# A change to a kernel

A Trainium2 kernel in raw Bass. Each change is traced through the code before it is run; then its result is given, and at the end why.

## The inputs

From the reference program:

~~~python
D_MODEL = 1024
BATCH = 1
SEQ = 256
DEPTH = 2
D_FF = 2816
N_EVEN = (DEPTH + 1) // 2
N_ODD = DEPTH // 2
N_ADA = 9
EPS = 1e-6
NEG_INF = -1e30
Q_BLOCK = 128
CONV_WIDTH = 512
CONV_GROUPS = 8
CONV_TAPS = 3
MLA_HEADS = 8
MLA_NOPE = 64
MLA_ROPE = 32
MLA_V = 64
Q_LORA = 256
KV_LORA = 128
ROPE_THETA = 10000.0
HY_IN = 3 * CONV_WIDTH + Q_LORA + KV_LORA + MLA_ROPE
HY_MIX = CONV_WIDTH + MLA_HEADS * MLA_V
NSA_HEADS = 16
NSA_KV_HEADS = 2
NSA_GROUP = NSA_HEADS // NSA_KV_HEADS
NSA_DK = 64
CMP_BLOCK = 32
CMP_STRIDE = 16
CMP_HID = 128
SLC_BLOCK = 64
N_SEL = 8
WINDOW = 512
FORCE_SCORE = 1e4
NSA_KV_W = 2 * NSA_KV_HEADS * NSA_DK
NSA_IN = NSA_HEADS * NSA_DK + 3 * NSA_KV_W + 3 * NSA_HEADS
N_MIXERS = 2
CONV_WIDTH_2 = 31
N_HEADS = 8
HEAD_DIM = 64
QK_WIDTH = N_HEADS * 2 * HEAD_DIM
V_WIDTH = N_HEADS * 2 * HEAD_DIM
RMS_EPS = 1e-6
SUBLN_EPS = 1e-5
LN_EPS = 1e-5
N_CONV_LAYERS = (DEPTH + 1) // 2
N_ATTN_LAYERS = DEPTH // 2
_drawn_inputs = setup_inputs
def setup_inputs(seed=0):
    out = dict(first_inputs(seed))
    for name, value in second_inputs(seed + 1).items():
        if name != "x":
            out[name + "_2"] = value
    return out
def setup_inputs(seed=0):
    import zlib
    import numpy as np
    out = dict(_drawn_inputs(seed))
    spreads = {}
    factors = {'norm_g': 3.615,
     'hy_q_norm': 8.0,
     'hy_kv_norm': 8.0,
     'nsa_cmp_pe': 21.264,
     'nsa_gate_b': 23.262,
     'attn_lambda_q1_2': 6.694,
     'attn_lambda_q2_2': 3.944,
     'conv_b_pw1_2': 2.667,
     'conv_ln_b_2': 2.809}
    for name, (base, spread) in spreads.items():
        noise = np.random.default_rng([zlib.crc32(name.encode()), seed]).standard_normal(out[name].shape)
        drawn = base * np.exp(spread * noise) if base else spread * noise
        out[name] = __import__('jax').numpy.asarray(drawn.astype(out[name].dtype))
    for name, factor in factors.items():
        out[name] = (out[name] * factor).astype(out[name].dtype)
    return out
~~~

## The kernel

This version passes the check below. Parts that the changes do not touch are left out, as marked.

~~~python
import math
from contextlib import ExitStack
from itertools import groupby
import numpy as np
import concourse.bass as bass
from concourse import mybir
F32 = mybir.dt.float32
F32R = mybir.dt.float32r
BF16 = mybir.dt.bfloat16
I32 = mybir.dt.int32
ALU = mybir.AluOpType
ACT = mybir.ActivationFunctionType
AXX = mybir.AxisListType.X
P = 128
# ... lines 15 to 17 left out
KD = D // P
# ... lines 19 to 21 left out
SLAB = 2048
# ... lines 23 to 25 left out
PAIR = 4
NPAIR = 2 * NADA * KD // PAIR
# ... lines 28 to 31 left out
def inv_freq():
    half = 16
    return (np.float32(10000.0) ** (-np.arange(half, dtype=np.float32) / np.float32(half))).astype(np.float32)
# ... lines 35 to 66 left out
    def take(self, name, n=1):
        v = self.get(name, 0)
        self[name] = v + n
        return v
def program(nc, x_in, pos_in, vec_in, con_in, ada_in, stream_in, out):
    ctx = ExitStack()
    with ctx:
# ... lines 74 to 77 left out
        def sem(name):
            return ctx.enter_context(nc.semaphore(name))
        raw = [sb(f"raw{s}", [P, SLAB]) for s in range(3)]
        hi = [sb(f"hi{s}", [P, SLAB], F32R) for s in range(3)]
        lo = [sb(f"lo{s}", [P, SLAB], F32R) for s in range(3)]
        ada_raw = sb("ada_raw", [P, 2, 2 * SLAB])
        ada_acc = sb("ada_acc", [P, PAIR * P])
# ... lines 85 to 99 left out
        cact = sb("cact", [P, 8])
        mod = sb("mod", [P, 2 * NADA * KD])
        gain = sb("gain", [P, KD])
        gate = sb("gate", [P, KD])
        gate_bias = sb("gate_bias", [P, KD])
        eps_ = sb("eps", [P, 2])
        ident = sb("ident", [P, P])
        ones = {n: sb(f"ones{n}", [P, P]) for n in (1024, 256, 128)}
        one = sb("one", [P, 2])
        ident_b = sb("ident_b", [P, P], BF16)
        causal_b = sb("causal_b", [P, P], BF16)
        dist_b = sb("dist_b", [P, TT, T], BF16)
        cmp_b = sb("cmp_b", [P, TT, NCMP], BF16)
        slope_b = sb("slope_b", [P, 8, P], BF16)
        zero_b = sb("zero_b", [P, 512], BF16)
        small = sb("small", [P, 208])
        hid = sb("hid", [P, 2 * NCMP])
        hid4 = sb("hid4", [P, 2, 4 * NCMP])
        qT = sb("qT", [P, KD, T])
        kT = sb("kT", [P, KD, T])
        vt = sb("vt", [P, TT, D])
        ot = sb("ot", [P, TT, D])
        pr = sb("pr", [P, 3, 2 * T])
        pT = sb("pT", [P, 2, 2 * T])
        nmax = sb("nmax", [P, 4, 4])
        sums = sb("sums", [P, 3, 8])
        nsums = sb("nsums", [P, 2, 12])
        rec = sb("rec", [P, 12])
        gates = sb("gates", [P, TT, 48])
        head_sq = sb("head_sq", [P, 2, 4])
        ratio = sb("ratio", [P, 2, 2])
        Y = ps("Y", [P, KD, T])
        AB = ps("AB", [P, 2, 512])
        M = ps("M", [P, 512])
        N = ps("N", [P, 512])
        x_loaded = sem("x_loaded")
        vec_loaded = sem("vec_loaded")
        con_loaded = sem("con_loaded")
        pos_loaded = sem("pos_loaded")
        raw_in = [sem(f"raw_in{s}") for s in range(3)]
        hi_done = [sem(f"hi_done{s}") for s in range(3)]
        lo_done = [sem(f"lo_done{s}") for s in range(3)]
        used = [sem(f"used{s}") for s in range(3)]
        ada_in_ = [sem(f"ada_in{s}") for s in range(3)]
# ... lines 144 to 149 stand in the diff
        x_new = sem("x_new")
        sq_ready = sem("sq_ready")
        pair_ready = sem("pair_ready")
        y_ready = sem("y_ready")
        stat_ready = sem("stat_ready")
        root_ready = sem("root_ready")
        rstd_ready = sem("rstd_ready")
        u_ready = sem("u_ready")
        gate_set = sem("gate_set")
        lo_half = sem("lo_half")
        hh_ready = sem("hh_ready")
        h_ready = sem("h_ready")
        silu_done = sem("silu_done")
        gf_done = sem("gf_done")
        ghi_done = sem("ghi_done")
        glo_done = sem("glo_done")
        gf_scaled = sem("gf_scaled")
        dve_link = sem("dve_link")
        act_link = sem("act_link")
        stored = sem("stored")
        rope_in = sem("rope_in")
        rope_ready = sem("rope_ready")
        res_ready = sem("res_ready")
        read_act = sem("read_act")
        read_dve = sem("read_dve")
        u_copied = sem("u_copied")
        cu_done = sem("cu_done")
        yc_done = sem("yc_done")
        lat_u = sem("lat_u")
        lat_hi = sem("lat_hi")
        lat_ready = sem("lat_ready")
        kr_sum = sem("kr_sum")
        kr_ready = sem("kr_ready")
        yc_hi = sem("yc_hi")
        yc_split = sem("yc_split")
        s_ready = sem("s_ready")
        m_ready = sem("m_ready")
        p_ready = sem("p_ready")
        t_ready = sem("t_ready")
        pt_ready = sem("pt_ready")
        pv_done = sem("pv_done")
# ... lines 191 to 219 left out
        def v(name, i=0, n=1, rows=slice(None)):
# ... lines 221 to 257 left out
        WIDE = P
        def ada_chunks(buf):
            if buf < 2:
                w = ada_raw[:, buf, :].rearrange("p (k n) -> p k n", k=KD)
                return [w[:, k, :] for k in range(KD)]
            return [t[:, 2 * k:2 * k + 2, :].rearrange("p a b -> p (a b)") for t in
                    (kT[:, :, :], vt[:, :, :].rearrange("p a (b t) -> p (a b) t", t=T)) for k in range(KD // 2)]
        def first_bank(q):
            return [y_bank(2), AB[:, 0, :], AB[:, 1, :], y_bank(3)][q]
# ... lines 267 to 277 left out
        cu = ada_raw[:, 1, 0:4 * (T + 2)].rearrange("p (k t) -> p k t", k=4)
        kz = ada_raw[:, 0, :].rearrange("p (h m t) -> p h m t", h=8, m=2)
        upad = ada_raw[:, 0, 0:KD * (T + 30)].rearrange("p (k t) -> p k t", k=KD)
# ... lines 281 to 340 left out
        def step_slots(j):
            return [((j + r) % 3, (j + r) // 3 - 1) for r in range(3)]
        DEFERRED = (6, 8, 9, 11)
        def pre_gain(n):
            l, j = divmod(n - 6, 3)
            return v("mix_pre", l * KD, KD) if j == 1 else v("ffn_pre", (2 * l + j // 2) * KD, KD)
        def y_bank(b):
            return Y[:, 2 * b:2 * b + 2, :].rearrange("p k t -> p (k t)")
        ysq = kT
        def result_bank(eng, c, n, b):
            last = c["slab"] - c["ahead"] - 1
            if n % 3 == 1:
                j = last - 3 + b
                eng.wait_ge(used[j % 3], j // 3 + 1)
            elif b < 3:
                eng.wait_ge(y_ready, 3 * (n // 3 * 2 + n % 3 // 2) + b + 1)
            else:
                eng.wait_ge(used[last % 3], last // 3 + 1)
        @block.sync
        def _(sp):
            c = Count()
            def load(slot, slab, n):
                if not isinstance(n, int) or n:
                    sp.wait_ge(lo_done[slot], n)
                sp.dma_start(raw[slot][:, :], stream_in[bass.ds(slab, 1), :, :].rearrange("a p n -> (a p) n")
                             ).then_inc(raw_in[slot], 16)
            def next_slab():
                j = c.take("slab")
                load(j % 3, j, j // 3)
            def load_ada(buf, q, done):
                if done is not None:
                    sp.wait_ge(ada_mac, done)
                sp.dma_start(ada_raw[:, buf, :], ada_in[bass.ds(q, 1), :, :].rearrange("a p n -> (a p) n")
                             ).then_inc(ada_in_[buf], 16)
            def begin():
                sp.dma_start(vec[:, :], vec_in).then_inc(vec_loaded, 16)
                load_ada(0, 0, None)
                for n, to in enumerate((kT[:, :, :].rearrange("p k t -> p (k t)"),
                                        vt[:, :, :].rearrange("p a b -> p (a b)"))):
                    sp.dma_start(to, ada_in[1, :, n * SLAB:(n + 1) * SLAB]).then_inc(ada_in_[2], 16)
# ... lines 381 to 390 stand in the diff
                    next_slab()
                    next_slab()
                next_slab()
                if f == 0:
                    sp.wait_ge(ada_first, ADA_BEGIN)
                j0 = c.take("slab", 3 * NSTEP - 3) - 1
                (sa, na), (sb_, nb), (sw, nw) = step_slots(j0)
                def step(i, ada, a):
                    load(sb_, i * 3 + (j0 - 2), i + nb)
                    load(sw, i * 3 + (j0 - 1), i + nw)
                    if a:
                        load(sa, i * 3 + j0, i + (na + 1))
                    if ada:
                        load_ada(0, i + (q0 - 1), i * KD + KD * (q0 - 1 - ADA_PE))
                for flags, run in groupby(range(1, NSTEP), lambda i: (i <= n_ada, i < NSTEP - 1)):
                    run = list(run)
                    with sp.Fori(run[0], run[-1] + 1) as i:
                        step(i, *flags)
                c["slab"] -= 1
                next_slab()
            def mixer(order):
                base = c["slab"]
                for o in order:
                    j = c.take("slab")
                    load(j % 3, base + o, j // 3)
            def hybrid():
                base = c["slab"]
                def some(order):
                    for o in order:
                        j = c.take("slab")
                        load(j % 3, base + o, j // 3)
                some(HY_SLABS[0:3])
                load_ada(0, ADA_MIX[0], KD * (ADA_MIX[0] - ADA_PE))
                some(HY_SLABS[3:9])
                load_ada(0, ADA_MIX[1], KD * (ADA_MIX[1] - ADA_PE))
                some(HY_SLABS[9:14])
            def end():
                for k in range(0, KD, 2):
                    sp.wait_ge(x_new, c["x_new"] - KD + k + 2)
                    sp.dma_start(out[:, k:k + 2, :], x[:, k:k + 2, :]).then_inc(stored, 16)
                sp.wait_ge(stored, 16 * KD // 2)
            steps = {"begin": begin, "ffn": ffn, "hybrid": hybrid, "nsa": lambda: mixer(NSA_SLABS),
                     "conformer": lambda: mixer(range(12)), "diff": lambda: mixer(DIFF_SLABS), "end": end,
                     "add": lambda n: c.take("x_new", KD), "final": lambda: c.take("x_new", KD)}
            for kind, *a in plan:
                if kind in steps:
                    steps[kind](*a)
        @block.tensor
        def _(pe):
            c = Count()
            def slab():
                j = c.take("slab")
                pe.wait_ge(lo_done[j % 3], j // 3 + 1)
                return hi[j % 3], lo[j % 3], used[j % 3]
            def cols(q):
                pe.wait_ge(ada_mac, q * KD + KD * (1 - ADA_PE))
                for j in range(PAIR):
                    mm = nc.tensor.matmul(M[:, j * WIDE:(j + 1) * WIDE], ada_acc[:, j * P:(j + 1) * P],
                                          one[:, 0:1].to_broadcast([P, WIDE]), start=True, stop=True)
                mm.then_inc(ada_cols, 1)
            def keep_warm(n):
                for _ in range(n):
                    nc.tensor.matmul(AB[:, 1, :], zero_b[:, 0:P], zero_b[:, :], start=True, stop=True)
            def begin():
                def acc_cols(q, n, acc):
                    pe.wait_ge(ada_mac, n * KD)
                    for j in range(PAIR):
# ... lines 458 to 468 stand in the diff
                                                  start=(k == 0), stop=(k == KD - 1))
                    mm.then_inc(ada_first, 1)
                pe.wait_ge(const_ready, 1)
                pe.wait_ge(act_ready, 1)
                pe.wait_ge(ada_in_[0], 16)
                keep_warm(10)
                pe.wait_ge(ada_in_[2], 32)
                matvec(1, 2)
                acc_cols(0, 1, ada_acc)
# ... lines 478 to 485 stand in the diff
                    for t in range(TT):
                        mm = nc.tensor.matmul(M[:, t * WIDE:(t + 1) * WIDE], sq[:, t * P:(t + 1) * P], ones_[:, 0:WIDE],
                                              start=(i == 0 and t == 0), stop=(i == len(parts) - 1),
                                              skip_group_check=True)
                mm.then_inc(stat_ready, 1)
            def spread(fill=None):
                if fill:
                    keep_warm(fill[0])
                pe.wait_ge(root_ready, TT * c.take("stat") + TT)
                for t in range(TT):
                    mm = nc.tensor.matmul(N[:, t * P:(t + 1) * P], root[:, t:t + 1].to_broadcast([P, P]),
                                          ident[:, :], start=True, stop=True)
                mm.then_inc(rstd_ready, 1)
                if fill:
                    keep_warm(fill[1])
            def stat(n_chunks, ones_, base=0):
                s0 = c.take("sq", n_chunks)
                sums([(sq_ready, s0 + k + 1, hf[:, base + k, :]) for k in range(n_chunks)], ones_)
                spread()
            def tree_sums(sq):
                s0, p0 = c.take("sq", KD), c.take("pair", 3)
                sums([(sq_ready, s0 + 5, sq[:, 4, :]), (sq_ready, s0 + 6, sq[:, 5, :]),
                      (pair_ready, p0 + 3, sq[:, 0, :]), (sq_ready, s0 + 7, sq[:, 6, :]),
                      (sq_ready, s0 + 8, sq[:, 7, :])], ones[1024])
            def stat_tree(sq):
                tree_sums(sq)
                spread(fill=(4, 5))
            def norm(n):
                if n in DEFERRED:
                    c.take("sq", KD)
                elif n >= 6:
                    stat(KD, ones[1024])
                elif n:
                    stat_tree(hf)
                c.take("h", KD)
            def wait_h(k):
                pe.wait_ge(h_ready, c["h"] - KD + k + 1)
            def up(ab, slot, between=None):
                for cc in range(2):
                    if cc and between:
                        between()
# ... lines 527 to 531 left out
            def by_chunk(banks):
                js = [c.take("slab") for _ in banks]
                half = c.take("half") + 1
                for k in range(KD):
                    wait_h(k)
                    for i, (j, bank) in enumerate(zip(js, banks)):
                        s_ = j % 3
                        if i == 1 and k == 0:
                            pe.wait_ge(lo_half, half)
                        elif k == (0, KD // 2)[i]:
                            pe.wait_ge(lo_done[s_], j // 3 + 1)
                        for cc in range(2):
                            at = k * 2 * P + cc * P
                            mm = mm3(bank[:, cc * T:(cc + 1) * T], hi[s_][:, at:at + P], lo[s_][:, at:at + P],
                                     h_hi[:, k, :], h_lo[:, k, :], k == 0 and cc == 0, k == KD - 1,
                                     skip_group_check=True)
                        if k == KD - 1:
                            mm.then_inc(used[s_], 1)
            def down(slot, t_hi=g_hi, t_lo=g_lo, first=False, last=False):
                for n in range(KD):
                    for cc in range(2):
                        at = cc * D + n * P
                        mm = mm3(Y[:, n, :], hi[slot][:, at:at + P], lo[slot][:, at:at + P],
                                 t_hi[:, cc * T:(cc + 1) * T], t_lo[:, cc * T:(cc + 1) * T],
                                 first and n % 2 == 0 and cc == 0, False, skip_group_check=True)
# ... lines 557 to 559 left out
            def ffn(f):
# ... lines 561 to 567 left out
                up(0, ring[0][0], between=spread if f >= 4 else None)
# ... lines 569 to 646 left out
            def attention(groups, lead, beside=None):
                g0 = c.take("grp", len(groups))
                b0 = c.take("batch", groups[-1]["batch"] + 1)
                def scores(g):
# ... lines 651 to 655 left out
                    if "mask" in gr:
                        bank = score_bank(g, lead)
                        w = gr["room"] if not gr.get("flat") else 2 * gr["room"]
                        for u, (q_ap, k_ap) in enumerate(gr["units"]):
                            nc.tensor.matmul(bank[:, u * w:(u + 1) * w], q_ap, k_ap, start=(u == 0), stop=False,
                                             skip_group_check=True)
# ... lines 662 to 664 left out
                        nc.tensor.matmul(out_, l_ap, r_ap.unsqueeze(1).to_broadcast([P, n, r]), start=False, stop=True,
                                         skip_group_check=True).then_inc(s_ready, 1)
# ... lines 667 to 721 left out
            def hybrid():
                held = {}
                def half(cc, outs=None):
# ... lines 725 to 736 left out
                for k in range(3):
                    pe.wait_ge(sq_ready, s0 + k + 1)
                    for t in range(TT):
                        at = (k // 2 * TT + t) * WIDE
                        mm = nc.tensor.matmul(M[:, at:at + WIDE], hf[:, k, t * P:(t + 1) * P],
                                              ones[(256, 256, 128)[k]][:, 0:WIDE], start=(k == 0 and t == 0), stop=(k > 0),
                                              skip_group_check=True)
                mm.then_inc(stat_ready, 2)
                half(0, y_bank(1))
                pe.wait_ge(root_ready, TT * c.take("stat", 2) + 2 * TT)
                for i in range(2 * TT):
                    mm = nc.tensor.matmul(N[:, i * P:(i + 1) * P], root4[:, i:i + 1].to_broadcast([P, P]), ident[:, :],
                                          start=True, stop=True)
                mm.then_inc(rstd_ready, 2)
                half(1)
# ... lines 752 to 789 left out
                def piece(reader, cc):
                    def run():
# ... lines 792 to 794 left out
                        half(cc)
                    return run
                def out_part(j, chunks):
# ... lines 798 to 800 left out
                    for k in chunks:
# ... lines 802 to 808 left out
                        for cc in range(2):
                            at = k * 2 * P + cc * P
                            mm = mm3(Y[:, 2 * j + cc, :], w_hi[:, at:at + P], w_lo[:, at:at + P], th, tl,
                                     k == 0 and cc == 0, k == KD - 1, skip_group_check=True)
# ... lines 813 to 834 left out
            def nsa():
# ... lines 836 to 846 left out
                def compressed(kv, between):
# ... lines 848 to 851 left out
                    for j in range(16):
# ... lines 853 to 857 left out
                        between(j)
# ... lines 859 to 1009 left out
        def _(pool):
# ... lines 1011 to 1019 left out
            def diagonals():
                for k in range(KD):
# ... lines 1022 to 1025 left out
                    nc.gpsimd.tensor_tensor(diag[k % 2][:, 0:n, :], ident[:, :].unsqueeze(1).to_broadcast([P, n, P]),
                                            w.unsqueeze(2).to_broadcast([P, n, P]), ALU.mult
# ... lines 1028 to 1040 left out
        def _(act):
            c = Count()
            def link(ins):
                act_n = c.take("link") + 1
                ins.then_inc(act_link, 1)
# ... lines 1046 to 1051 left out
            def next_slab():
                if c.get("ahead", 0):
                    c["ahead"] -= 1
                else:
                    j = c.take("slab")
                    split(j % 3, j // 3)
# ... lines 1058 to 1062 left out
            def begin():
                act.wait_ge(vec_loaded, 16)
                nc.scalar.activation(cact[:, :], v("c", 0, 8), ACT.Silu).then_inc(act_ready, 1)
# ... lines 1066 to 1072 left out
            def deviation():
                act.wait_ge(stat_ready, c.take("stat") + 1)
                nc.scalar.activation(root[:, :], M[:, 0:TT * WIDE:WIDE], ACT.Sqrt, bias=eps_[:, 0:1]).then_inc(sqrt_ready, 1)
# ... lines 1076 to 1192 left out
            def read(ins):
                c.take("read_a")
                ins.then_inc(read_act, 1)
            def operand():
                return c.take("hh", KD)
            def attention(groups, lead, beside=None, evict=None):
                g0 = c.take("grp", len(groups))
                b0 = c.take("batch", groups[-1]["batch"] + 1)
                for s_, gr in enumerate(groups):
# ... lines 1202 to 1220 left out
                    for u in range(gr.get("heads", len(gr["units"]))):
                        at = u * gr["room"]
                        ins = nc.scalar.activation(
                            pr[:, G % 3, at:at + gr["nk"]], score_bank(s_, lead)[:, at:at + gr["nk"]], ACT.Exp,
                            bias=nmax[:, G % 4, u:u + 1], accum_out=to_sums[:, gr["sums"] + u:gr["sums"] + u + 1])
                    ins.then_inc(p_ready, 1)
# ... lines 1227 to 1241 left out
            def hybrid():
# ... lines 1243 to 1265 left out
                nc.scalar.activation(root4[:, :], M[:, 0:2 * TT * WIDE:WIDE], ACT.Sqrt, bias=eps_[:, 0:1]
# ... lines 1267 to 1313 left out
            def nsa():
# ... lines 1315 to 1348 left out
                for g in range(2):
                    ins = nc.scalar.activation(
                        hid4[:, g, :].rearrange("p (u n) -> p u n", u=4),
                        N[:, g:g + 2 * (NCMP - 1) + 1:2].unsqueeze(1).to_broadcast([P, 4, NCMP]), ACT.Silu)
                ins.then_inc(hid_ready, 1)
# ... lines 1354 to 1403 left out
            def diff():
# ... lines 1405 to 1434 left out
                def evict(b_, b0):
# ... lines 1436 to 1441 left out
                    for h in range(2):
                        ins = nc.scalar.activation(hf[:, b_, h * P:(h + 1) * P], o[:, h * P:(h + 1) * P], ACT.Square,
                                                   accum_out=head_sq[:, pair % 2, 2 * t + h:2 * t + h + 1])
                    ins.then_inc(o_read, 1)
# ... lines 1446 to 1459 left out
        def _(dve):
            c = Count()
            def link(ins):
                n = c.take("link") + 1
                ins.then_inc(dve_link, 1)
# ... lines 1465 to 1469 left out
            def next_slab():
                if c.get("ahead", 0):
                    c["ahead"] -= 1
                else:
                    j = c.take("slab")
                    split(j % 3, j // 3)
# ... lines 1476 to 1480 left out
            def low_part(j, part):
                slot, at = j % 3, slice(part * SLAB // 2, (part + 1) * SLAB // 2)
                dve.wait_ge(hi_done[slot], j // 3 + 1)
                nc.vector.tensor_tensor(lo[slot][:, at], raw[slot][:, at], hi[slot][:, at].bitcast(F32), ALU.subtract
                                        ).then_inc(lo_done[slot] if part else lo_half, 1)
            def second_half():
                if "half_of" in c:
                    low_part(c.pop("half_of"), 1)
            def mac(buf, q, n, acc=ada_acc):
                dve.wait_ge(ada_in_[buf], n * 16 + 16)
                w = ada_chunks(buf)
                nc.vector.tensor_scalar(acc[:, :], w[0], cact[:, 0:1], None, ALU.mult).then_inc(ada_mac, 1)
                for k in range(1, KD):
                    dve.wait_ge(ada_mac, q * KD + (k - ADA_PE * KD))
                    nc.vector.scalar_tensor_tensor(acc[:, :], w[k], cact[:, k:k + 1], acc[:, :],
                                                   ALU.mult, ALU.add).then_inc(ada_mac, 1)
            def first_mod(q, n):
                dve.wait_ge(ada_first, n)
                nc.vector.tensor_tensor(mod[:, q * PAIR:(q + 1) * PAIR], first_bank(q)[:, 0:PAIR * WIDE:WIDE],
                                        v("ada_b", q * PAIR, PAIR), ALU.add).then_inc(ada_mod, 1)
            def mod_out(q):
                dve.wait_ge(ada_cols, q + (1 - ADA_BEGIN))
                at = q * PAIR
                b = vec[:, bass.ds(at + VEC["ada_b"][0], PAIR)]
                nc.vector.tensor_tensor(mod[:, bass.ds(at, PAIR)], M[:, 0:PAIR * WIDE:WIDE], b, ALU.add).then_inc(ada_mod, 1)
            def begin():
                nc.vector.memset(one[:, :], 1.0)
                nc.vector.memset(eps_[:, :], EPS)
                for n, t in ones.items():
                    nc.vector.memset(t[:, :], 1.0 / n)
                nc.vector.memset(pr[:, :, :], 0.0)
                nc.vector.memset(small[:, :], 0.0)
                nc.vector.memset(zero_b[:, :], 0.0).then_inc(const_ready, 1)
                dve.wait_ge(act_ready, 1)
                mac(0, ADA_PE, 0)
                dve.wait_ge(con_loaded, 16)
                con = hf[:, :, :].rearrange("p k t -> p (k t)")
                nc.vector.tensor_copy(ident[:, :], con[:, 0:P])
                nc.vector.tensor_copy(ident_b[:, :], con[:, 0:P])
                nc.vector.tensor_copy(causal_b[:, :], con[:, CON["causal"]:CON["causal"] + P])
                nc.vector.tensor_copy(dist_b[:, :, :].rearrange("p a b -> p (a b)"),
                                      con[:, CON["dist"]:CON["dist"] + TT * T])
                nc.vector.tensor_copy(cmp_b[:, :, :].rearrange("p a b -> p (a b)"),
                                      con[:, CON["cmp"]:CON["cmp"] + TT * NCMP])
                for h in range(8):
                    nc.vector.tensor_scalar(slope_b[:, h, :], con[:, 0:P], -SLOPES[h], None, ALU.mult)
                nc.vector.tensor_copy(small[:, 0:4], con[:, CON["row_ok"]:CON["row_ok"] + 4]
                                      ).then_inc(const_ready, 1)
                mac(1, ADA_PE + 1, 0, gf)
# ... lines 1530 to 1543 stand in the diff
                c1 = 6.28125
                c2 = 2 * pi - c1
                ang, turns, cos_in = qT[:, 1, :], qT[:, 2, :], qT[:, 3, :]
                dve.wait_ge(pos_loaded, 16)
                dve.wait_ge(const_ready, 2)
                link(nc.vector.tensor_copy(ang, qT[:, 0, :].bitcast(I32)))
                link(nc.vector.tensor_scalar(ang, ang, small[:, 2:3], None, ALU.mult))
                link(nc.vector.tensor_scalar(turns, ang, 1 / (2 * pi), big, ALU.mult, ALU.add))
                link(nc.vector.tensor_scalar(turns, turns, -big, None, ALU.add))
                link(nc.vector.scalar_tensor_tensor(ang, turns, -c1, ang, ALU.mult, ALU.add))
                link(nc.vector.scalar_tensor_tensor(ang, turns, -c2, ang, ALU.mult, ALU.add))
                top = float(np.nextafter(np.float32(pi), np.float32(0)))
                link(nc.vector.tensor_scalar(ang, ang, top, -top, ALU.min, ALU.max))
                link(nc.vector.scalar_tensor_tensor(cos_in, ang, -1.0, ang, ALU.mult, ALU.max))
                nc.vector.tensor_scalar(cos_in, cos_in, -1.0, pi / 2, ALU.mult, ALU.add).then_inc(rope_in, 1)
            def rsqrt(y, value, t, done=None):
                link(nc.vector.tensor_scalar(y.bitcast(I32), value.bitcast(I32), -0.5, float(0x5f3759df),
                                             ALU.mult, ALU.add))
                for step in range(3):
                    link(nc.vector.tensor_tensor(t, value, y, ALU.mult))
                    link(nc.vector.scalar_tensor_tensor(t, t, -0.5, y, ALU.mult, ALU.mult))
                    last = nc.vector.scalar_tensor_tensor(y, t, 1.5, y, ALU.add, ALU.mult)
                    if step == 2 and done is not None:
                        last.then_inc(done, 1)
                    else:
                        link(last)
            def root_of(eps, scale=None):
                dve.wait_ge(stat_ready, c.take("stat") + 1)
                vh, tmp = var[:, 0:TT], var[:, TT:2 * TT]
                link(nc.vector.tensor_scalar(vh, M[:, 0:TT * WIDE:WIDE], eps, -0.5, ALU.add, ALU.mult))
                link(nc.vector.tensor_scalar(root[:, :].bitcast(I32), vh.bitcast(I32), -0.5, RSQRT_SEED,
                                             ALU.mult, ALU.add))
                for step in range(3):
                    for t in range(TT):
                        y = root[:, t:t + 1]
                        nc.vector.scalar_tensor_tensor(tmp[:, t:t + 1], y, y, vh[:, t:t + 1], ALU.mult, ALU.mult
                                                       ).then_inc(dve_link, 1)
                    at = c.take("link", TT)
                    last = step == 2 and scale is None
                    for t in range(TT):
                        y = root[:, t:t + 1]
# ... lines 1585 to 1593 left out
            def root_of_sqrt():
# ... lines 1595 to 1597 left out
                nc.vector.tensor_scalar(vh, M[:, 0:TT * WIDE:WIDE], EPS, -0.5, ALU.add, ALU.mult).then_inc(dve_link, 1)
# ... lines 1599 to 1605 left out
                for t in range(TT):
                    y = root[:, t:t + 1]
                    dve.wait_ge(dve_link, at + t + 1)
                    nc.vector.scalar_tensor_tensor(y, tmp[:, t:t + 1], 1.5, y, ALU.add, ALU.mult
                                                   ).then_inc(root_ready, 1)
            def rstd_of(eps, scale=None, copy=True):
                root_of(eps, scale)
                dve.wait_ge(rstd_ready, c["stat"])
                if copy:
                    link(nc.vector.tensor_copy(rstd[:, :], N[:, 0:T]))
            def low_half(n, k):
                dve.wait_ge(hh_ready, c["hh"] + k + 1)
                nc.vector.scalar_tensor_tensor(h_lo[:, k, :], x[:, k, :], pre_gain(n)[:, k:k + 1],
                                               h_hi[:, k, :].bitcast(F32), ALU.mult, ALU.subtract).then_inc(h_ready, 1)
            def square_sum(n):
                dve.wait_ge(sq_ready, SQ_DONE["norm", n])
                nc.vector.tensor_reduce(rstd[:, :], hf[:, :, :].rearrange("p k t -> p t k"), AXX, ALU.add
                                        ).then_inc(acc_ready, 1)
            def norm(n):
                if n in DEFERRED:
                    c.take("hh", KD)
                    c.take("h", KD)
                    square_sum(n)
                    return
                if n < 6:
                    l, j = divmod(n, 3)
                    dve.wait_ge(ada_mod, c["mod"])
                    link(nc.vector.scalar_tensor_tensor(gain[:, :], modv(l, 3 * j + 1, 0, KD), 1.0,
                                                        v("norm_g", n * KD, KD), ALU.add, ALU.mult))
                    g = gain[:, :]
                else:
                    g = pre_gain(n)
                if n >= 6:
                    second_half()
                if n:
                    root_of_sqrt()
                    dve.wait_ge(rstd_ready, c["stat"])
                u0 = c.take("u", KD)
                hh0 = c.take("hh", KD)
                c.take("h", KD)
                for k in range(KD + 1):
# ... lines 1647 to 1652 stand in the diff
                        if n < 6:
                            ins = nc.vector.scalar_tensor_tensor(
                                h_lo[:, j, :], hf[:, j, :], modv(n // 3, 3 * (n % 3), j),
                                h_hi[:, j, :].bitcast(F32), ALU.add, ALU.subtract)
                        else:
                            ins = nc.vector.tensor_tensor(h_lo[:, j, :], hf[:, j, :], h_hi[:, j, :].bitcast(F32),
                                                          ALU.subtract)
                        ins.then_inc(h_ready, 1)
                    if k == 3:
                        second_half()
            def gate_mul(g, b_bank):
                dve.wait_ge(silu_done, g + 1)
                if not isinstance(g, int) or g:
                    dve.wait_ge(glo_done, g)
                nc.vector.tensor_tensor(gf[:, :], silu[:, :], b_bank, ALU.mult).then_inc(gf_done, 1)
            def gate_scaled(g, a_bank, b_bank, slot_b, n_b):
                dve.wait_ge(used[slot_b], n_b)
                dve.wait_ge(glo_done, g)
                for to, from_ in ((silu, a_bank), (gf, b_bank)):
                    nc.vector.tensor_tensor(to[:, :].rearrange("p (a t) -> p a t", a=2),
                                            from_.rearrange("p (a t) -> p a t", a=2),
                                            rstd[:, :].unsqueeze(1).to_broadcast([P, 2, T]), ALU.mult
                                            ).then_inc(up_scaled if to is silu else gf_scaled, 1)
                dve.wait_ge(silu_done, g + 1)
                dve.wait_ge(gf_scaled, g + (1 - NSTEP * 4))
                nc.vector.tensor_tensor(gf[:, :], gf[:, :], silu[:, :], ALU.mult).then_inc(gf_done, 1)
            def gate_lo(g, to_hi=g_hi, to_lo=g_lo):
                dve.wait_ge(ghi_done, g + 1)
                nc.vector.tensor_tensor(to_lo[:, :], gf[:, :], to_hi[:, :].bitcast(F32), ALU.subtract
                                        ).then_inc(glo_done, 1)
            def ffn(f):
                q0, n_ada = ADA_FFN.get(f, (0, 0))
                a0 = c.take("ada0", n_ada)
                g0 = c.take("g", NSTEP)
                next_slab()
                next_slab()
                next_slab()
                if f >= 4:
                    root_of(EPS)
                j0 = c.take("slab", 3 * NSTEP - 4) - 1
# ... lines 1693 to 1731 left out
            def add(n):
                c.take("x_new", KD)
                half = 0.5 if n % 3 != 1 else 1.0
# ... lines 1735 to 1737 left out
                def gates_():
# ... lines 1739 to 1746 left out
                    ins = nc.vector.tensor_scalar(gate[:, :], g_src, half, None, ALU.mult)
                    if n >= 6 and n % 3 != 1:
                        ins.then_inc(gate_set, 1)
                        dve.wait_ge(gate_set, c.take("gate_set") + 1)
                    else:
                        link(ins)
# ... lines 1753 to 1757 left out
                def second_low():
                    if n_ahead:
                        low_part(j0 + 1, 0)
                        c["half_of"] = j0 + 1
# ... lines 1762 to 1889 left out
            def turn(n_chunks, gain_=None, first=0, own=None):
                for m in range(n_chunks // 2):
                    bk = bank() if own is None else own
                    dve.wait_ge(hh_ready, c["hh"] - KD + first + 2 * m + 2)
                    for cc in range(2):
                        k = first + 2 * m + cc
                        if gain_ is None:
                            ins = nc.vector.tensor_tensor(h_lo[:, k, :], halves(bk)[cc], h_hi[:, k, :].bitcast(F32),
                                                          ALU.subtract)
                        else:
                            ins = nc.vector.scalar_tensor_tensor(h_lo[:, k, :], halves(bk)[cc], gain_,
                                                                 h_hi[:, k, :].bitcast(F32), ALU.mult, ALU.subtract)
                        ins.then_inc(h_ready, 1)
            def hybrid():
# ... lines 1904 to 1909 left out
                mac(0, ADA_MIX[0], c.take("ada0"))
# ... lines 1911 to 1915 left out
                nc.vector.tensor_scalar(vh, M[:, 0:2 * TT * WIDE:WIDE], EPS, -0.5, ALU.add, ALU.mult).then_inc(dve_link, 1)
# ... lines 1917 to 1955 left out
                for at in (64, 96):
                    nc.vector.tensor_copy(kT[at:at + 32, :, :], hf[64:96, 1, :].unsqueeze(1).to_broadcast([32, 8, T])
# ... lines 1958 to 1960 left out
                for h in range(0, 8, 2):
                    passing() if h < 6 else ready(4)
                    nc.vector.tensor_tensor(qT[64:128, h:h + 2, :],
                                            banks[h // 2][64:128, :].rearrange("p (h t) -> p h t", h=2),
                                            turns_[64:128, :].unsqueeze(1).to_broadcast([64, 2, T]), ALU.mult
# ... lines 1966 to 1972 left out
                def batch(t, bt):
                    reciprocals(bt, 8)
                    nc.vector.tensor_tensor(ot[:, t, 0:512].rearrange("p (h n) -> p h n", h=8),
                                            out_bank(bt)[:, :].rearrange("p (h n) -> p h n", h=8),
                                            rec[:, 0:8].unsqueeze(2).to_broadcast([P, 8, 64]), ALU.mult
# ... lines 1978 to 1996 left out
                mac(0, ADA_MIX[1], c.take("ada0"))
                mod_out(ADA_MIX[1])
                c["mod"] = ADA_MIX[1] + 1
            def nsa():
# ... lines 2001 to 2009 left out
                for kv in range(2):
# ... lines 2011 to 2013 left out
                    for half in range(2):
                        at = kv * 32 + half * 16
                        pe_ = vec[:, VEC["pe"][0] + at:VEC["pe"][0] + at + 16:2].unsqueeze(2).to_broadcast([P, 8, NCMP])
                        for g in range(2):
                            ins = nc.vector.tensor_tensor(to[:, g, 8 * half:8 * half + 8, :],
                                                          src[:, g, :, half:half + NCMP, 0], pe_, ALU.add)
                    ins.then_inc(blk_ready, 1)
# ... lines 2021 to 2029 left out
                nc.vector.tensor_tensor(gates[:, :, :], y_bank(3)[:, 0:96].rearrange("p (a b) -> p a b", a=TT),
                                        v("gate_b", 0, 48).unsqueeze(1).to_broadcast([P, TT, 48]), ALU.add
# ... lines 2032 to 2042 left out
                def compressed_values():
# ... lines 2044 to 2047 left out
                    for g in range(2):
                        ins = nc.vector.tensor_tensor(
                            vblk[g].rearrange("p (u d) -> p u d", u=4),
                            bk[0:4 * NCMP, g * 64:(g + 1) * 64].unsqueeze(1).to_broadcast([4 * NCMP, 4, 64]),
                            head_of.unsqueeze(2).to_broadcast([4 * NCMP, 4, 64]), ALU.mult)
                    ins.then_inc(read_dve, 1)
                    c.take("read_d")
                    next_slab()
                def batch(b_, bt):
# ... lines 2057 to 2070 left out
                    nc.vector.tensor_tensor(to[:, 0:w].rearrange("p (h n) -> p h n", h=nh),
                                            out_bank(bt)[:, 0:w].rearrange("p (h n) -> p h n", h=nh),
                                            rec[:, at:at + nh].unsqueeze(2).to_broadcast([P, nh, 64]), ALU.mult
# ... lines 2074 to 2092 left out
            def conformer():
# ... lines 2094 to 2098 left out
                def taps(j):
                    n = taps_dve[j]
                    for tap in range(n):
                        for k in (j, j + 1):
                            src = upad[:, k, tap:tap + T]
                            at = c.take("link")
                            if tap == 0:
                                ins = nc.vector.tensor_scalar(qT[:, k, :], src, v("w_dw", k), v("b_dw", k), ALU.mult,
                                                              ALU.add)
                            else:
                                dve.wait_ge(dve_link, at - 1)
                                ins = nc.vector.scalar_tensor_tensor(qT[:, k, :], src, v("w_dw", tap * KD + k),
                                                                     qT[:, k, :], ALU.mult, ALU.add)
                            ins.then_inc(dve_link, 1)
# ... lines 2113 to 2141 left out
            def diff():
# ... lines 2143 to 2154 left out
                def batch(b_, bt):
# ... lines 2156 to 2165 left out
                    nc.vector.tensor_tensor(o, o, rec[:, 0:4].rearrange("p (t h) -> p t h", t=TT).unsqueeze(3
                                            ).to_broadcast([P, TT, 2, P]), ALU.mult).then_inc(ot_ready, 1)
# ... lines 2168 to 2187 left out
def slab_of(*cols):
# ... lines 2189 to 2191 left out
    return a.reshape(KD, P, 2 * P).transpose(1, 0, 2).reshape(P, SLAB)
def rows_slab(a):
    return a.reshape(2, P, D).transpose(1, 0, 2).reshape(P, SLAB)
# ... lines 2195 to 2206 left out
def all_slabs(i):
    for layer in range(2):
        for half in range(2):
            w13 = i["ff_w13"][layer, half]
            if half:
                if layer == 0:
# ... lines 2213 to 2221 left out
                    yield uq.transpose(1, 0, 2, 3).reshape(P, SLAB)
# ... lines 2223 to 2227 left out
                else:
# ... lines 2229 to 2235 left out
                    for kv in range(2):
                        yield i["nsa_cmp_w1"][0, kv].reshape(16, P, P).transpose(1, 0, 2).reshape(P, SLAB)
                    yield from wide(i["nsa_w_out"][0])
            yield from ffn_slabs(w13[:, 0:FF], w13[:, FF:], i["ff_w2"][layer, half])
    for layer in range(2):
        for half in range(2):
            if half:
# ... lines 2243 to 2250 left out
            yield from ffn_slabs(i["ffn_w_gate_2"][layer, half], i["ffn_w_up_2"][layer, half],
                                 i["ffn_w_down_2"][layer, half])
# ... lines 2253 to 2271 left out
def layout(inputs):
    i = {k: np.asarray(a) for k, a in inputs.items()}
    ada = i["ada_w"].reshape(2, KD, P, NPAIR // 2, PAIR * P).transpose(0, 3, 2, 1, 4).reshape(NPAIR, P, 2 * SLAB)
# ... lines 2275 to 2293 left out
~~~

## The check

Each version is built for the chip and then run in the instruction-level simulator with its race detector on. The run must end, and the outputs must be finite and agree with the reference within bounds. A version can fail by a data race, a semaphore race, a deadlock, NaN or inf, wrong values, a read of memory that it has not written, or a refusal by the build. The simulator fills memory that was never written with NaN and refuses most reads of bytes that still belong to an earlier tile.

## Change 1, to the kernel above

~~~diff
--- before.py
+++ after.py
@@ -144,6 +144,8 @@
         ada_mac = sem("ada_mac")
         ada_cols = sem("ada_cols")
         ada_first = sem("ada_first")
+        ada_part = sem("ada_part")
+        ada_late = [sem(f"ada_late{s}") for s in range(2)]
         ada_mod = sem("ada_mod")
         act_ready = sem("act_ready")
         const_ready = sem("const_ready")
@@ -381,10 +383,13 @@
                 sp.dma_start(x[:, :, :], x_in).then_inc(x_loaded, 16)
                 sp.dma_start(hf[:, :, :].rearrange("p k t -> p (k t)")[:, 0:NCON], con_in).then_inc(con_loaded, 16)
                 load_ada(1, 2, None)
+                next_slab()
+                sp.wait_ge(ada_mac, KD)
+                for n in range(2):
+                    half = slice(n * SLAB, (n + 1) * SLAB)
+                    sp.dma_start(ada_raw[:, 0, half], ada_in[3, :, half]).then_inc(ada_late[n], 16)
+                next_slab()
                 sp.dma_start(qT[:, 0, :].bitcast(I32), pos_in.partition_broadcast(P)).then_inc(pos_loaded, 16)
-                load_ada(0, 3, KD)
-                next_slab()
-                next_slab()
             def ffn(f):
                 q0, n_ada = ADA_FFN.get(f, (0, 0))
                 if f:
@@ -458,11 +463,9 @@
                         mm = nc.tensor.matmul(first_bank(q)[:, j * WIDE:(j + 1) * WIDE], acc[:, j * P:(j + 1) * P],
                                               one[:, 0:1].to_broadcast([P, WIDE]), start=True, stop=True)
                     mm.then_inc(ada_first, 1)
-                def matvec(q, buf, between=None):
+                def matvec(q, buf):
                     w = ada_chunks(buf)
                     for j in range(PAIR):
-                        if j == PAIR - 1 and between:
-                            between()
                         for k in range(KD):
                             mm = nc.tensor.matmul(first_bank(q)[:, j * WIDE:(j + 1) * WIDE],
                                                   w[k][:, j * P:(j + 1) * P], cact[:, k:k + 1].to_broadcast([P, WIDE]),
@@ -478,8 +481,20 @@
                 tree_sums(hf)
                 keep_warm(10)
                 acc_cols(2, 2, gf)
-                pe.wait_ge(ada_in_[0], 32)
-                matvec(3, 0, between=spread)
+                pe.wait_ge(ada_late[0], 16)
+                w = ada_chunks(0)
+                for j in range(PAIR):
+                    for k in range(KD // 2):
+                        nc.tensor.matmul(first_bank(3)[:, j * WIDE:(j + 1) * WIDE], w[k][:, j * P:(j + 1) * P],
+                                         cact[:, k:k + 1].to_broadcast([P, WIDE]), start=(j == 0 and k == 0), stop=False,
+                                         skip_group_check=True)
+                spread()
+                pe.wait_ge(ada_part, KD // 2)
+                for j in range(PAIR):
+                    mm = nc.tensor.matmul(first_bank(3)[:, j * WIDE:(j + 1) * WIDE], ada_acc[:, j * P:(j + 1) * P],
+                                          one[:, 0:1].to_broadcast([P, WIDE]), start=False, stop=True,
+                                          skip_group_check=True)
+                mm.then_inc(ada_first, 1)
             def sums(parts, ones_):
                 for i, (done, n, sq) in enumerate(parts):
                     pe.wait_ge(done, n)
@@ -1530,14 +1545,23 @@
                 root_of_sqrt()
                 first_mod(1, 1)
                 first_mod(0, 2)
-                next_slab()
-                low_part(c["slab"], 0)
-                low_part(c.take("slab"), 1)
+                first_mod(2, 3)
+                next_slab()
+                dve.wait_ge(ada_late[1], 16)
+                w = ada_chunks(0)
+                for k in range(KD // 2, KD):
+                    if k == KD // 2:
+                        ins = nc.vector.tensor_scalar(ada_acc[:, :], w[k], cact[:, k:k + 1], None, ALU.mult)
+                    else:
+                        dve.wait_ge(ada_part, k - KD // 2)
+                        ins = nc.vector.scalar_tensor_tensor(ada_acc[:, :], w[k], cact[:, k:k + 1], ada_acc[:, :],
+                                                             ALU.mult, ALU.add)
+                    ins.then_inc(ada_part, 1)
+                c["half_of"] = c.take("slab")
                 c["ahead"] = 2
-                first_mod(2, 3)
                 first_mod(3, 4)
                 dve.wait_ge(rstd_ready, c["stat"])
-                c["ada0"] = 2
+                c["ada0"] = 1
             def rope_angles():
                 pi = math.pi
                 big = 1.5 * 2.0 ** 23
@@ -1647,6 +1671,8 @@
                     if k < KD:
                         nc.vector.scalar_tensor_tensor(hf[:, k, :], x[:, k, :], g[:, k:k + 1], N[:, 0:T],
                                                        ALU.mult, ALU.mult).then_inc(u_ready, 1)
+                    if n == 0 and k == 0:
+                        low_part(c["half_of"], 0)
                     if k:
                         j = k - 1
                         dve.wait_ge(hh_ready, hh0 + k)
~~~

### Trace

1. The diff, in its order.
- Semaphores: adds `ada_part` and `ada_late[0..1]`.
- SP `begin`: slab 0 is queued first; then `ada_mac >= KD`; pair 3 goes into `ada_raw[:, 0]` as two halves on `ada_late`; then slab 1; then the positions into `qT`. `load_ada(0, 3, KD)` is gone, with its increment of `ada_in_[0]`.
- PE `matvec`: loses `between`.
- PE tail: pair 3 is split. Chunks 0 to 3 go through matmuls, then `spread()`, then a matmul on `ada_acc` adds to `first_bank(3)`, which is `y_bank(3)`.
- DVE `begin`: `first_mod(2, 3)` moves up; a loop sums chunks 4 to 7 into `ada_acc`; both halves of slab 1's low part leave; `half_of` is set; `ada0` becomes 1.
- DVE `norm`: `low_part(c["half_of"], 0)` is added at n = 0, k = 0.

2. Halves and chunks. `ada_chunks(0)` views 4096 columns as k = 8 by n = 512. SLAB is 2048, so half 0 holds chunks 0 to 3 and half 1 holds chunks 4 to 7. PE waits `ada_late[0] >= 16` and reads `range(KD // 2)`, which is 0 to 3. DVE waits `ada_late[1] >= 16` and reads 4 to 7. Each transfer has its own semaphore, and 16 is the full count, as the Trainium skill's page "DMA: Bandwidth & Descriptors" requires for landed data. Shapes are [128, 2048] on both sides.

3. Could pair 3 overwrite pair 0 while it is being read? Pair 0 is read from buffer 0 by `mac(0, ADA_PE, 0)`, whose eight instructions each increment `ada_mac`. Each one after the first waits for its predecessor: k = 1 needs 1, k = 7 needs 7. A count of 8 is therefore the eighth read finished, and `sp.wait_ge(ada_mac, KD)` asks for 8. The printed PE code reads pair 0 only through `ada_acc`. Nothing overlaps.

4. Counts on `ada_in_[0]`. Formerly pair 0 gave 16 and pair 3 gave 32. Now only pair 0 counts, so the next load, in the FFN, brings it to 32. `mac` waits `n * 16 + 16`; with `ada0 = 1`, n = 1 asks for 32. PE's wait for 32 is removed with the load, and its earlier `pe.wait_ge(ada_in_[0], 16)` is still met. The FFN's use of `a0` is in left-out lines; `a0 = c.take("ada0", n_ada)` carries the new base to it, as `c.take("ada0")` does for the mixer.

5. Is `ada_acc` free when the new loop writes it? Its last reader is `acc_cols(0, 1, ada_acc)`, the second increment of `ada_first`. DVE has passed `first_mod(0, 2)`, which waits for 2, and also `first_mod(2, 3)`. That count also implies the earlier `mac` writes landed, since PE waited for them. Inside the loop k = 4 writes and makes `ada_part` 1; k = 5 waits 1, k = 6 waits 2, k = 7 waits 3 and makes 4. PE waits `KD // 2` = 4. Every read of a partial sum by the same engine has its own wait, so pipeline depth does not matter here.

6. The later write of `ada_acc` by the FFN's `mac` comes after DVE's `first_mod(3, 4)`. That needs the final PE increment, attached to the last matmul reading `ada_acc`; the Trainium skill states that matmuls complete in program order. SP's reload of buffer 0 waits `ada_first >= ADA_BEGIN`. If that constant is 4 (its line is left out; four pairs are handled in begin), the count covers PE's direct reads of chunks 0 to 3 and, through `ada_part`, DVE's reads of 4 to 7.

7. Accumulation in `y_bank(3)`. The only `start` is at j = 0, k = 0. By the Trainium skill's PSUM page it clears the written bits of the whole bank over all four quadrants, since the output has 128 partitions, and writes columns 0 to 127. For j = 1, k = 0 the bits in columns 128 to 255 are clear, so it overwrites and sets them; k = 1 to 3 add. Likewise j = 2 and 3. `spread` writes bank N, so no bit here is touched. The last four matmuls have `start=False` and add the partition sum of `ada_acc` times 1. The result is the sum over chunks 0 to 3 of w·c plus the same over 4 to 7: the full matvec. `first_bank(3)[:, 0:PAIR * WIDE:WIDE]` then reads columns 0, 128, 256, 384, all written.

8. Bank collisions. While PE writes y_bank(3), DVE may be in `first_mod(2, 3)` reading AB bank 1. PE's last printed write there is `acc_cols(2, 2, gf)`, which carries the increment waited for; `keep_warm(10)` comes before it. `spread()` has no fill, so it adds no writes to AB. Moving this read earlier only shortens its exposure to later writes. DVE reads y_bank(3) after count 4 and N after `rstd_ready`.

9. Could the new waits form a cycle? PE reaches `ada_first` 3 after `tree_sums` and `ada_mac` 16, neither needing DVE past `root_of_sqrt`. DVE then needs slab 0's `hi_done` and `ada_late[1]`; SP needs only `ada_mac` 8. PE needs `ada_late[0]`, then `root_ready`, issued by DVE before `first_mod(1, 1)`, then `ada_part` 4. DVE issues those without asking for anything that PE does after `ada_first` 3. Then DVE asks for `ada_first` 4 and `rstd_ready`, both already reachable.

10. Slab 1. `next_slab()` takes slab 0, and `c["half_of"] = c.take("slab")` stores 1, leaving the count at 2; with `ahead` = 2 the FFN's third `next_slab` takes slab 2. Same as before. In `norm(0)`, k = 0 issues `u_ready` and `low_part(1, 0)`, which increments `lo_half`; k = 1 and 2 handle h; at k = 3 `second_half()` pops 1 and increments `lo_done[1]`. The key is read before it is popped. Total increments on `lo_half` and `lo_done[1]` are unchanged.

11. Does PE use the second half too soon? `by_chunk` waits `lo_half` at i = 1, k = 0 and `lo_done` at k = 4. Chunks 0 to 3 cover columns 0 to 1023, exactly part 0. A user waiting `lo_done` up front is also safe. Where ffn(0) calls them is left out, but both printed forms carry their wait.

12. Can `low_part` inside `norm(0)` stall against ACT? It waits `hi_done[1] >= 1`. The former code had the same wait earlier, ahead of every `u_ready` of norm 0, and ACT's program is not edited, so ACT delivers slab 1 without needing those increments. SP now puts slab 1 behind `ada_mac` 8, as before. DVE's later h steps are only delayed.

13. Operands: the new DVE forms use fp32 SBUF tensors starting at partition 0 and a [P, 1] scalar; the new matmuls read SBUF and write one bank. `cact` and `one` are covered by `act_ready` and `const_ready`. Three more semaphores are small against the 256 on the core, of which some are reserved, though the full list is not printed.

14. Weighing: no fault was found. The riskiest new access is the DVE reuse of `ada_acc` between two PE reads; `dve.wait_ge(ada_first, n)` in `first_mod(0, 2)` and `pe.wait_ge(ada_part, KD // 2)` close it. The remaining doubt is in unseen FFN lines that might assume the old count on `ada_in_[0]`. The forecast is that the version passes.

Verdict before the run: it passes the check (chance of passing: 90 in 100).

### Result

The version passed the check. It also gave the right result on a Trainium2 chip.

## Why change 1 passed

A near version failed with a semaphore race:

~~~text
SemaphoreRace: PE (I-806) waits for semaphore $116 ada_in0 >= 32, which can be met by SP (I-61) (incremented it to 32) and also by SP (I-62) (incremented it to 48): on hardware the wait may pass after either.
~~~

From that version to this one:

~~~diff
--- before.py
+++ after.py
@@ -146,4 +146,5 @@
         ada_first = sem("ada_first")
         ada_part = sem("ada_part")
+        ada_late = [sem(f"ada_late{s}") for s in range(2)]
         ada_mod = sem("ada_mod")
         act_ready = sem("act_ready")
@@ -387,5 +388,5 @@
                 for n in range(2):
                     half = slice(n * SLAB, (n + 1) * SLAB)
-                    sp.dma_start(ada_raw[:, 0, half], ada_in[3, :, half]).then_inc(ada_in_[0], 16)
+                    sp.dma_start(ada_raw[:, 0, half], ada_in[3, :, half]).then_inc(ada_late[n], 16)
                 next_slab()
                 sp.dma_start(qT[:, 0, :].bitcast(I32), pos_in.partition_broadcast(P)).then_inc(pos_loaded, 16)
@@ -481,5 +482,5 @@
                 keep_warm(10)
                 acc_cols(2, 2, gf)
-                pe.wait_ge(ada_in_[0], 32)
+                pe.wait_ge(ada_late[0], 16)
                 w = ada_chunks(0)
                 for j in range(PAIR):
@@ -1547,5 +1548,5 @@
                 first_mod(2, 3)
                 next_slab()
-                dve.wait_ge(ada_in_[0], 48)
+                dve.wait_ge(ada_late[1], 16)
                 w = ada_chunks(0)
                 for k in range(KD // 2, KD):
@@ -1561,5 +1562,5 @@
                 first_mod(3, 4)
                 dve.wait_ge(rstd_ready, c["stat"])
-                c["ada0"] = 3
+                c["ada0"] = 1
             def rope_angles():
                 pi = math.pi
~~~

Pair 3 now arrives as two DMAs in flight together, and PE starts on the first while the second may still be moving. The easiest break is to count both on one semaphore. The near version did so: both incremented `ada_in_[0]`, already at 16 from pair 0, and PE used `pe.wait_ge(ada_in_[0], 32)`. The message names that PE wait and two SP increments, to 32 and to 48; the differing lines show these are likely the two halves.

The Trainium skill's DMA page gives the rule. A DMA's 16 is a sum of separate engine completions, so with two DMAs sharing a semaphore, early completions of the later one can fill the count before the earlier has landed. PE could then read chunks 0 to 3 too soon. The near version's 48 on DVE asks for every increment of the three loads, so the fault lies in the 32.

Here `.then_inc(ada_late[n], 16)` gives each half its own semaphore. `pe.wait_ge(ada_late[0], 16)` covers columns 0 to 2047, chunks 0 to 3; `dve.wait_ge(ada_late[1], 16)` covers chunks 4 to 7. With only pair 0 left on `ada_in_[0]` (16), `c["ada0"] = 1` makes the next `mac` wait for 32, where the near version's 3 asked for 64.

The trace in hindsight. The forecast was right. Step 2 decided it: one semaphore per half and a full 16 at each reader, which is the point where the near version failed. Step 4 recounts correctly: 16 from pair 0, then 32 for n = 1. Step 14 ranks the reuse of `ada_acc` as the riskiest access; steps 5 and 6 close that, but the near run points at the semaphore of the halves. Step 4 rested on left-out FFN lines, step 6 on the unprinted value of `ADA_BEGIN`, and steps 11 and 12 on unseen callers and ACT lines. The check found no fault from these, and the chip run gave the right result; neither prints the missing lines.

To carry over. When one load is split into two DMAs in flight together so that a reader can start on the first part, check that each part has its own semaphore, and recount every later wait on the semaphore the load used to increment.
